# A change to a kernel

A Trainium2 kernel in raw Bass. Each change is traced through the code before it is run; then its result is given, and at the end why.

## The inputs

From the reference program:

~~~python
D_MODEL = 1024
BATCH = 1
SEQ = 256
DEPTH = 2
HEAD_DIM = 64
H_SB = 4
H_FOX = 4
H_MLA = 4
H_DIL = 4
N_HEADS_OUT = H_SB + H_FOX + H_MLA + H_DIL
D_MIX = N_HEADS_OUT * HEAD_DIM
Q_BLOCK = 128
ROPE_THETA = 10000.0
MLA_Q_LORA = 256
MLA_KV_LORA = 128
MLA_NOPE = 64
MLA_ROPE = 32
MLA_V = HEAD_DIM
DIL_BRANCHES = ((128, 1), (512, 4), (2048, 16))
N_BR = len(DIL_BRANCHES)
N_SB = 3 * H_SB * HEAD_DIM
N_FOX = 3 * H_FOX * HEAD_DIM + H_FOX
N_MLA = MLA_Q_LORA + MLA_KV_LORA + MLA_ROPE
N_DIL = 3 * N_BR * H_DIL * HEAD_DIM
N_IN = N_SB + N_FOX + N_MLA + N_DIL
N_GROUPS = 4
EXPERTS_PER_GROUP = 4
N_EXPERTS = N_GROUPS * EXPERTS_PER_GROUP
TOP_K = 2
D_EXPERT = 512
MOE_BLOCK = 256
LN_EPS = 1e-5
RMS_EPS = 1e-6
D_FF = ((8 * D_MODEL // 3 + 127) // 128) * 128
FFN_HALF = 0.5
N_SUB = 3
ML_HEADS = 4
ML_QK = D_MODEL // 2
ML_V = D_MODEL
ML_DK = ML_QK // ML_HEADS
ML_DV = ML_V // ML_HEADS
ML_CHUNK = 64
ML_IN = 2 * ML_QK + 2 * ML_V + 2 * ML_HEADS
MB_EXPAND = 2
MB_GROUPS = 4
def setup_inputs(seed=0):
    out = dict(first_inputs(seed))
    for name, value in second_inputs(seed + 1).items():
        if name != "x":
            out[name + "_2"] = value
    return out
def setup_inputs(seed=0):
    import zlib
    import numpy as np
    out = dict(_drawn_inputs(seed))
    spreads = {}
    factors = {'b_forget': 3.361,
     'g_cq': 7.152,
     'g_ckv': 5.346,
     'g_head': 4.293,
     'b_group': 8.0,
     'b_expert': 8.0,
     'mb_conv_b_2': 8.0,
     'mb_D_2': 3.714}
    for name, (base, spread) in spreads.items():
        noise = np.random.default_rng([zlib.crc32(name.encode()), seed]).standard_normal(out[name].shape)
        drawn = base * np.exp(spread * noise) if base else spread * noise
        out[name] = __import__('jax').numpy.asarray(drawn.astype(out[name].dtype))
    for name, factor in factors.items():
        out[name] = (out[name] * factor).astype(out[name].dtype)
    return out
~~~

## The kernel

This version passes the check below. Parts that the changes do not touch are left out, as marked.

~~~python
from contextlib import ExitStack, contextmanager
import math
import numpy as np
import concourse.bass as bass
from concourse import mybir
F32 = mybir.dt.float32
F32R = mybir.dt.float32r
ALU = mybir.AluOpType
ACT = mybir.ActivationFunctionType
AX = mybir.AxisListType.X
P = 128
RAW = 3
SPLIT = 2
PIECE = 2048
NEG = -1e30
LOG1P_SERIES_BELOW = 0.03
class Tally:
    def __init__(self):
        self.count, self.around = 0, []
    def at(self, more=0, times=1, per=1):
        value = times * ((self.count + more) // per)
# ... lines 22 to 24 left out
    def add(self, n=1):
        self.count += n
TALLIES = ("raw", "piece", "proj", "tr_act", "tr_dve", "turn", "row", "y", "mlp", "pe_step",
           "act_step", "dve_step", "head", "group", "gathered", "block", "even", "odd", "fixed", "chunk", "ada", "over", "root", "stick")
class Tallies:
    def __init__(self):
        self.raw, self.piece, self.proj = Tally(), Tally(), Tally()
# ... lines 32 to 36 left out
        self.pe_step, self.act_step, self.dve_step = Tally(), Tally(), Tally()
        self.all = (self.raw, self.piece, self.proj, self.tr_act, self.tr_dve, self.turn, self.row,
                    self.y, self.mlp, self.pe_step, self.act_step, self.dve_step, self.head, self.group,
# ... lines 40 to 46 left out
    def add(self, **more):
        for name, n in more.items():
            self.all[TALLIES.index(name)].add(n)
    @contextmanager
    def loop(self, engine, n, per):
        before = self.counts()
# ... lines 53 to 147 left out
def build(nc, A, out):
    S, D = A["x"].shape[1:]
    L = A["w_in"].shape[0]
    NT = S // P
    KD = D // P
    E, FE = A["w1"].shape[1], A["w1"].shape[3]
# ... lines 154 to 164 left out
    with ctx:
# ... lines 166 to 193 left out
        K4 = 4 * KD * S
        XTh = at("XTh", [P, KD, S], F32R, wide_at)
        XTl = at("XTl", [P, KD, S], F32R, wide_at + K4)
        OTh = at("OTh", [P, KD, S], F32R, feat_at)
        OTl = at("OTl", [P, KD, S], F32R, feat_at + K4)
        OT = [at(f"OT{part}", [P, KD, S], F32R, proj_at + 4 * part * (N_IN + 4)) for part in range(2)]
        MTh = at("MTh", [P, 2 * KD, S], F32R, feat_at)
        MTl = at("MTl", [P, 2 * KD, S], F32R, proj_at)
# ... lines 202 to 218 left out
        Xh = at("Xh", [P, NT, KD, P], F32R, feat_at + 4 * 4096)
        Xl = at("Xl", [P, NT, KD, P], F32R, Y_at)
# ... lines 221 to 234 left out
        c_wide = mid_all[:, 0:KD * 63].rearrange("p (k n) -> p k n", n=63)
# ... lines 236 to 238 left out
        rows = sb("rows", [P, L, D])
# ... lines 240 to 245 left out
        wr_h = ctx.enter_context(nc.sbuf_tensor("wr_h", [P, L, KD, 20], F32R))
        wr_l = ctx.enter_context(nc.sbuf_tensor("wr_l", [P, L, KD, 20], F32R))
# ... lines 248 to 254 left out
        g_cq, g_ckv, g_head = const("g_cq", L, 2), const("g_ckv", L), const("g_head", L, KD)
        ml_norm, mb_norm = const("ml_norm", KD), const("mb_norm", 16)
        conv_w, conv_b = const("conv_w", 4, 24), const("conv_b", 24)
        mb_head, D_skip = const("mb_head", 2, 32), const("D_skip", 16)
        c_feat = sb("c_feat", [P, KD])
# ... lines 260 to 274 left out
        w_router = temp[:, 0:L * KD * 20].rearrange("p (l k n) -> p l k n", l=L, k=KD)
# ... lines 276 to 283 left out
        raw_used = sem("raw_used")
# ... lines 285 to 316 left out
        ada_added = sem("ada_added")
# ... lines 318 to 418 left out
        N_BLOCKS = E + N_OVER
        TAKEN = [(0, 0), (0, 1)]
        for f in range(E - 1):
            TAKEN += [(f + 1, 0), (f + 1, 1), (f, 2)]
        TAKEN += [(E - 1, 2)]
# ... lines 424 to 439 left out
        def split_scalar(act, t, n=PIECE, raw_ahead=0):
# ... lines 441 to 446 left out
        def split_vector(dve, t, n=PIECE, raw_ahead=0):
# ... lines 448 to 467 left out
        def products_ready(eng, t, more=1):
            eng.wait_ge(piece_done, t.piece.at(more + SPLIT))
        KH = KD // 2
# ... lines 471 to 489 left out
        def project_tensor(pe, t, lhs, widths, depth=2, arrived=None, behind=None, narrow=None, single={}, between=None,
                           by_tile=None):
            first = t.piece.count
            for j, n in enumerate(widths):
# ... lines 494 to 497 left out
                for k in range(0 if j in single or (j == 0 and by_tile) else depth):
# ... lines 499 to 516 left out
                if j in single:
                    split_arrived(pe, t)
                    single[j](parts(t, n), 2 * (j % 2)).then_inc(piece_done, 1)
                    t.add(raw=1, piece=1)
                t.add(proj=1)
                if behind:
                    behind(j)
# ... lines 524 to 526 left out
        def project_move(eng, t, split, tt, widths, take, depth=2, behind=None, more=0,
                         single={}, beyond=()):
            first = t.piece.count
            def split_next():
                if not sizes:
                    return
                if t.piece.count + t.ahead - first in beyond:
                    t.add(raw=1)
                    if split is split_vector:
                        eng.wait_ge(raw_used, t.raw.at(RAW + t.ahead))
                split(eng, t, sizes.pop(0))
            sizes = [single.get(j, KH * n) for j, n in enumerate(widths) for _ in range(1 if j in single else depth)]
            sizes = (sizes + [PIECE] * more)[t.ahead:]
            depths = [1 if j in single else depth for j in range(len(widths))]
            for j, n in enumerate(widths):
                depth = depths[j]
                for k in range(depth):
                    split_next()
                    if k == depth - 1:
                        eng.wait_ge(piece_done, t.piece.at(1 + SPLIT + k))
                        take(j, ps[:, 2 * (j % 2) + tt, 0:n]).then_inc(proj_act if tt == 0 else proj_dve, 1)
                for k in range(depth):
                    used(t)
                t.add(proj=1)
                if behind:
                    behind(j)
# ... lines 553 to 670 left out
        def rsqrt_scalar(act, t, n):
# ... lines 672 to 675 left out
            t.add(act_step=1)
# ... lines 677 to 684 left out
        def softplus_vector(dve, t, n):
            u, e, l, s, m, o = (small[:, i, 0:n] for i in (0, 1, 2, 3, 4, 5))
            nc.vector.scalar_tensor_tensor(s, u, -1.0, u, ALU.mult, ALU.max).then_inc(dve_did, 1)
            t.add(dve_step=1, act_step=1)
            dve.wait_ge(act_did, t.act_step.at())
# ... lines 690 to 703 left out
        def softplus_scalar(act, t, n):
# ... lines 705 to 708 left out
            t.add(dve_step=1, act_step=1)
# ... lines 710 to 832 left out
        def mlp_up_tensor(pe, t, n, between=None):
            pieces, blocks = n // 256, n // P
            for m in range(2):
# ... lines 836 to 839 left out
                for i in range(pieces):
                    split_arrived(pe, t)
                    wh, wl = parts(t, n)
                    for f in range(blocks):
                        to = ps[:, 2 * m + f // 2, (f % 2) * S:(f % 2 + 1) * S]
                        columns = slice(f * P, (f + 1) * P)
                        for b in range(KD // pieces):
                            k = i * (KD // pieces) + b
                            last = product(to, (wh[:, b, columns], wl[:, b, columns]), (XTh[:, k, :], XTl[:, k, :]),
                                           start=(i == 0 and b == 0 and f % 2 == 0),
                                           stop=(i == pieces - 1 and b == KD // pieces - 1 and f % 2 == 1))
# ... lines 851 to 925 left out
            nc.vector.tensor_tensor(extra_l[k][:, :], ring[:, j, :], extra_h[k][:, :].bitcast(F32),
                                    ALU.subtract).then_inc(raw_used, 1)
# ... lines 928 to 939 stand in the diff
            by_row = w.rearrange("p k (i h n) -> p k h i n", h=2, n=512)
            for i in range(first, last):
                g, k = i // KD, i % KD
                if g < 4:
                    load_piece(sp, t, by_row[:, k, g % 2, 4 * (g // 2):4 * (g // 2) + 4, :])
                else:
                    load_piece(sp, t, w[:, 2 * k:2 * k + 2, 8 * D:9 * D])
        def ada_tensor(pe, t, first, last):
            for i in range(first, last):
                g, k = i // KD, i % KD
                part = sum(end < i for end in ADA_ENDS)
                opens, closes = i == ADA_STARTS[part], i == ADA_ENDS[part]
                if opens and ADA_BANKS[part] == 7:
# ... lines 953 to 955 left out
                for q in range(4):
# ... lines 957 to 959 left out
                    else:
                        j, m, feature = 1 + q % 2, 2, 2 * k + q // 2
                        start, stop = feature == 0, feature == KD - 1
                    at_column = 31 - ada_row(j, m) % 32
                    done_ = nc.tensor.matmul(ps[32 * j:32 * j + 32, ADA_BANKS[part], :], c_wide[:, feature, at_column:at_column + 32],
                                             piece[:, q, :], start=start, stop=stop)
                done_.then_inc(raw_used, 1)
# ... lines 967 to 969 left out
        def ada_vector(dve, t, l, part, ring_from=0):
            g = ADA_STARTS[part] // KD
            if part == 0:
                dve.wait_ge(raw_used, t.raw.at(RAW + 1))
            else:
                dve.wait_ge(raw_used, t.raw.at(RAW + RING.index(ADA_ENDS[part]) + 1 - ring_from))
            parts_ = [(slice(0, P), g % 2)] if g < 4 else [(slice(32, 64), 0), (slice(64, 96), 1)]
            for where, h in parts_:
                to = rows[where, l, h * 512:(h + 1) * 512]
                last = nc.vector.tensor_tensor(to, to, ps[where, ADA_BANKS[part], :], ALU.add)
            last.then_inc(ada_added, 1)
            t.add(ada=1)
# ... lines 982 to 992 left out
        def stage_scalar(act, t, first=False):
# ... lines 994 to 997 left out
            split_scalar(act, t)
            silu_scalar(act, t, 512)
            for _ in range(5):
                split_scalar(act, t)
# ... lines 1002 to 1004 left out
        def stage_vector(dve, t, first=False):
# ... lines 1006 to 1009 left out
            for _ in range(3):
                split_vector(dve, t)
            h_vector(dve, t, 512, 4)
            for _ in range(3):
                split_vector(dve, t)
# ... lines 1015 to 1039 left out
        def mlp_scalar(act, t, n):
            extra_scalar(act, t, 0, 0)
            split_scalar(act, t, raw_ahead=1)
            silu_scalar(act, t, 512)
            for _ in range(2):
                split_scalar(act, t, raw_ahead=1)
# ... lines 1046 to 1053 left out
            split_scalar(act, t, raw_ahead=1)
# ... lines 1055 to 1060 left out
        def mlp_vector(dve, t, n):
            extra_vector(dve, t, 0, 0, 1)
            split_vector(dve, t, raw_ahead=1)
            split_vector(dve, t, raw_ahead=1)
            h_vector(dve, t, 512, 3)
            split_vector(dve, t, raw_ahead=1)
# ... lines 1067 to 1074 left out
            split_vector(dve, t, raw_ahead=1)
# ... lines 1076 to 1079 left out
            for _ in range(3):
                used(t)
            t.add(mlp=1, raw=2)
# ... lines 1083 to 1092 stand in the diff
                    f, part = TAKEN[u - 4]
                    if part == 0:
                        sp.wait_ge(first_half_used, t.fixed.at(f + 1))
                    elif part == 1:
# ... lines 1097 to 1099 left out
                for m in range(2):
                    if k < 2:
                        w = A[("w1", "w3")[m]][l, e].rearrange("(p j) n -> p j n", j=KD)[:, 4 * k:4 * k + 4, :]
# ... lines 1103 to 1107 left out
            t.add(fixed=E)
# ... lines 1109 to 1151 left out
        def over_pool(pool, l):
# ... lines 1153 to 1159 left out
            for tt in range(NT):
                last = nc.gpsimd.tensor_tensor(Xl[:, tt, :, :], X[:, tt, :].rearrange("p (f j) -> p j f", j=KD),
# ... lines 1162 to 1167 left out
            for o in range(N_OVER):
                for c in range(6):
# ... lines 1170 to 1176 left out
                    pool.indirect_dma_start(over_w[n % 3], None, table,
                                            bass.IndirectOffsetOnAxis(ap=over_row[:, 4 * o + r:4 * o + r + 1], axis=0),
                                            bounds_check=L * E * 256 - 1, oob_is_err=False).then_inc(over_ready[n % 3], 16)
# ... lines 1180 to 1199 left out
        def expert_tensor(pe, t):
            for g, of in enumerate(GROUPS):
# ... lines 1202 to 1206 left out
                for j in range(KD):
# ... lines 1208 to 1220 left out
            def up(f, a):
                u = TAKEN.index((f, a))
# ... lines 1223 to 1225 left out
                for j in range(4 * a, 4 * a + 4):
                    for hf in range(2):
                        c = (j % 4) * 512 + hf * 256
                        last = nc.tensor.matmul(ps[64 * hf:64 * hf + 64, f % 2, :], columns[:, j, :],
                                                w[:, :, c:c + 256], start=(j == 0), stop=(j == KD - 1))
# ... lines 1231 to 1238 left out
            def down(f):
                u = TAKEN.index((f, 2))
# ... lines 1241 to 1253 left out
            def over_up(o, c):
# ... lines 1255 to 1258 left out
                for j in range(4 * a, 4 * a + 4):
                    for hf in range(2):
                        at_ = (j % 4) * 512 + hf * 256
                        last = nc.tensor.matmul(ps[64 * hf:64 * hf + 64, 2 + m, 0:256], columns[:, j, :],
                                                over_w[n % 3][:, at_:at_ + 256], start=(j == 0), stop=(j == KD - 1))
# ... lines 1264 to 1289 left out
            for f in range(E):
                o = f // 2
                shared, opens = o < N_OVER, f % 2 == 0
                if f + 1 < E:
# ... lines 1294 to 1296 left out
                if f + 1 < E:
# ... lines 1298 to 1307 left out
                if f + 1 < E:
# ... lines 1309 to 1311 left out
            t.add(block=N_BLOCKS, even=8, odd=8, fixed=E, chunk=6 * N_OVER, over=N_OVER)
            pe.wait_ge(y_moved, t.fixed.at())
            pe.wait_ge(over_y_moved, t.over.at())
        def expert_scalar(act, t):
# ... lines 1316 to 1340 left out
            def over_store(o):
# ... lines 1342 to 1346 left out
                r = 64 * (E + o)
# ... lines 1348 to 1351 left out
            for f in range(E):
# ... lines 1353 to 1355 left out
                if f + 1 < E:
# ... lines 1357 to 1360 left out
            t.add(block=N_BLOCKS, even=8, odd=8, fixed=E, chunk=6 * N_OVER, over=N_OVER)
            split_ahead(act, t, split_scalar)
        def expert_vector(dve, t, l, first, second):
# ... lines 1364 to 1378 left out
                    dve.wait_ge(gather_to_dve, t.gathered.at(4 * g + i + 1))
                    nc.vector.tensor_copy(XG[GROUPS[g]][:, 2 * i + 1, 0:n], ps[:, 3, 0:n]).then_inc(gather_dve, 1)
            choose_slots(0)
# ... lines 1382 to 1388 stand in the diff
            t.add(group=3, gathered=12)
            nc.vector.tensor_scalar(Y[:, :, :], X[:, :, :], ALPHA, None, ALU.mult)
            def hidden(f):
# ... lines 1392 to 1401 left out
            for f in range(E):
# ... lines 1403 to 1407 left out
                if f + 1 < E:
# ... lines 1409 to 1414 left out
                if f + 1 < E:
                    turned_hidden(f + 1)
            t.add(block=N_BLOCKS, even=8, odd=8, fixed=E, chunk=6 * N_OVER, over=N_OVER)
            split_ahead(dve, t, split_vector)
# ... lines 1419 to 1448 left out
        W_IN = [512, 512, 512, 420, 512, 512, 384, 512, 512, 384, 384]
        W_AT = [0, DIL, DIL + 512, FOX + 768, DIL + 1024, 512, None, None, 1024, DIL + 1536, DIL + 1920]
        UQ, UKV = 6, 7
# ... lines 1452 to 1454 left out
        def attention_sync(sp, t, l):
            w, of_latents = A["w_in"][l], {UQ: A["w_uq"][l], UKV: A["w_ukv"][l]}
            unit = 0
            for j, n in enumerate(W_IN):
# ... lines 1459 to 1462 left out
                for piece in pieces:
                    if unit - 2 in ADA_UNITS:
                        i = ADA_UNITS.index(unit - 2)
                        ada_sync(sp, t, l, i, i + 1)
                    load_piece(sp, t, blocks_of(piece))
                    unit += 1
                t.add(proj=1)
# ... lines 1470 to 1476 stand in the diff
                else:
                    ada_sync(sp, t, l, x, x + 1)
# ... lines 1479 to 1499 left out
        def take_in(tt):
            move = nc.scalar.copy if tt == 0 else nc.vector.tensor_copy
            def take(j, src):
                if j in (UQ, UKV):
                    return move((q_mla if j == UQ else kv)[:, tt, :], src)
                return move(proj[:, tt, W_AT[j]:W_AT[j] + W_IN[j]], src)
            return take
        def attention_prepare_tensor(pe, t):
# ... lines 1508 to 1536 left out
            def behind(j):
# ... lines 1538 to 1556 left out
                elif j == UQ:
# ... lines 1558 to 1560 left out
                elif j == UKV:
# ... lines 1562 to 1569 left out
            def between(u):
                if u in ADA_UNITS:
                    i = ADA_UNITS.index(u)
# ... lines 1573 to 1576 left out
            project_tensor(pe, t, x_lhs, W_IN, by_tile=first_x_tile_arrived, behind=behind, between=between,
                           single={UQ: of_latents(0, 2), UKV: of_latents(2, 1)})
# ... lines 1579 to 1583 left out
        def attention_prepare_scalar(act, t, l):
            def behind(j):
                if j == 3:
# ... lines 1587 to 1594 left out
                    t.add(act_step=1, dve_step=2)
# ... lines 1596 to 1599 left out
                if j == 5:
                    t.add(dve_step=3, root=1)
                    turn_scalar(act, t, latent_blocks(l)[1])
                    t.add(pe_step=1)
# ... lines 1604 to 1610 left out
                    transposed_move_scalar(act, t, input_blocks(4, 8)[1])
                    transposed_move_scalar(act, t, mla_blocks()[1])
            turned_x_scalar(act, t, 0, X_BANKS)
# ... lines 1614 to 1620 stand in the diff
            t.add(pe_step=1, act_step=2, dve_step=5, stick=8)
        def rotate(dve, x1, x2, cos, sin, shape, at=(temp[:, 768:1536], temp[:, 1536:2304])):
            n = int(np.prod(shape[1:]))
# ... lines 1624 to 1639 left out
        def attention_prepare_vector(dve, t, l):
# ... lines 1641 to 1648 left out
            def forget_steps():
# ... lines 1650 to 1660 left out
                t.add(dve_step=2, act_step=1)
# ... lines 1662 to 1679 left out
            def forget_rows():
                dve.wait_ge(pe_did, t.pe_step.at(1))
                t.add(pe_step=1)
# ... lines 1683 to 1714 left out
            def behind(j):
# ... lines 1716 to 1730 left out
                if j == 5:
                    ada_vector(dve, t, l, 0)
# ... lines 1733 to 1735 left out
                elif j == UQ:
                    stick_z(0)
                    stick_z(1)
                elif j == UKV:
# ... lines 1740 to 1745 left out
                elif j == 9:
                    transposed_move_vector(dve, t, input_blocks(4, 8)[1])
                    transposed_move_vector(dve, t, mla_blocks()[1])
                    dve.wait_ge(act_did, t.act_step.at(1))
                    STT(sb_sp, sb_z, 0.0, sb_sp, ALU.max, ALU.add).then_inc(dve_did, 1)
                    t.add(dve_step=1)
            if l == 0:
                turned_x_vector(dve, t, 0, 0, X_BANKS)
                turned_x_vector(dve, t, 0, 1, X_BANKS)
# ... lines 1755 to 1761 stand in the diff
                last = TT(sb_z[:, h, :], sb_z[:, h, :], ps[:, 6 + h % 2, 0:384], ALU.subtract)
                last.then_inc(stick_read, 1)
            dve.drain().then_inc(dve_did, 1)
            t.add(dve_step=1, act_step=2, stick=8)
# ... lines 1766 to 1770 left out
        def stick_tensor(pe, t):
            pe.wait_ge(act_did, t.act_step.at(4))
# ... lines 1773 to 1777 left out
            t.add(pe_step=2, act_step=4, dve_step=11, stick=8)
        def stick_vector(dve, t):
            dve.wait_ge(pe_did, t.pe_step.at(1))
            nc.vector.tensor_copy(heads_out[:, :, 0:4, :],
                                  ps[:, 6, :].rearrange("p (h t d) -> p t h d", h=4, t=NT)).then_inc(dve_did, 1)
            t.add(pe_step=1, dve_step=1)
# ... lines 1784 to 1813 left out
        def ada_in_ring(pe, t, i):
            n = RING.index(i)
            t.add(raw=n)
            pe.wait_ge(raw_used, t.raw.at(RAW))
            ada_tensor(pe, t, i, i + 1)
            t.add(raw=-n - 1)
        def out_split_scalar(act, t, unit):
            split_scalar(act, t, raw_ahead=RING.index(OUT_UNITS[unit]) - t.ahead)
        def out_split_vector(dve, t, unit):
            n = RING.index(OUT_UNITS[unit])
            dve.wait_ge(raw_used, t.raw.at(RAW + n))
            split_vector(dve, t, raw_ahead=n - t.ahead)
        def turned_out(part, b):
            return OT[part][:, b, :]
# ... lines 1828 to 1860 left out
        def softmax_heads_tensor(pe, t):
# ... lines 1862 to 1895 left out
            turn(0)
            for i in range(NH):
                if i % 2 == 0 and i + 4 < NH:
# ... lines 1899 to 1905 stand in the diff
                if i in TURN_AT:
                    pe.wait_ge(dve_did, t.dve_step.at(1))
                    turn_out_tensor(pe, t, TURN_AT.index(i))
            t.add(head=NH)
        def softmax_heads_scalar(act, t, l):
# ... lines 1911 to 1924 left out
            for i in range(NH):
                if i + 1 < NH:
                    exponentials(i + 1)
                if i == NH - 2:
# ... lines 1929 to 1934 stand in the diff
                                         ACT.Square).then_inc(act_did, 1)
                if i in TURN_AT:
                    turn_out_scalar(act, t, TURN_AT.index(i), l)
            t.add(head=NH)
        def softmax_heads_vector(dve, t, l):
# ... lines 1940 to 1970 left out
            def mix_others():
                dve.wait_ge(act_did, t.act_step.at(2))
# ... lines 1973 to 1995 left out
            for i in range(NH):
                if i + 2 < NH:
                    mask(i + 2)
                if i == 0:
# ... lines 2000 to 2009 stand in the diff
                if i == WEIGH_AT:
                    head_roots_vector(dve, t, early, 0, 24)
# ... lines 2012 to 2015 left out
                if i in TURN_AT:
                    turn_out_vector(dve, t, TURN_AT.index(i), l)
            t.add(head=NH)
        def attention_finish_tensor(pe, t, l):
            def unit(n):
                j, k = OUT_UNITS[n]
                pe.wait_ge(raw_used, t.raw.at(RAW + RING.index(OUT_UNITS[n]) + 1))
# ... lines 2023 to 2032 left out
            pe.wait_ge(turned_lo, t.turn.at(1))
            unit(0)
# ... lines 2035 to 2041 stand in the diff
            pe.wait_ge(ada_added, t.ada.at(1))
            t.add(proj=2, act_step=3, dve_step=4, root=2)
        def attention_finish_scalar(act, t, l):
            act.wait_ge(dve_did, t.dve_step.at(3))
            nc.scalar.activation(late_sq, late.rearrange("p t h d -> p t (h d)"), ACT.Square).then_inc(act_did, 1)
            out_split_scalar(act, t, 2)
            turn_out_scalar(act, t, 3, l)
            out_split_scalar(act, t, 3)
# ... lines 2050 to 2053 left out
            t.add(raw=len(RING), piece=4, proj=2, act_step=3, dve_step=4, ada=6, root=2)
        def attention_finish_vector(dve, t, l):
            dve.wait_ge(act_did, t.act_step.at(3))
            head_means_vector(dve, late_sq, 24, 8)
# ... lines 2058 to 2064 stand in the diff
                dve.wait_ge(piece_done, t.piece.at(3 + j + SPLIT))
                nc.vector.scalar_tensor_tensor(Y[:, 1, s], X[:, 1, s], ALPHA, ps[:, 2 * j + 1, :], ALU.mult,
                                               ALU.add).then_inc(proj_dve, 1)
# ... lines 2068 to 2070 left out
            t.add(raw=len(RING), piece=4, proj=2, act_step=3, dve_step=4)
            projected(dve, t)
            nc.vector.scalar_tensor_tensor(Y[:, 0, :], X[:, 0, :], ALPHA, Y[:, 0, :], ALU.mult, ALU.add)
# ... lines 2074 to 2080 stand in the diff
                last = product(ps[0:20, 0, 0:S], (wr_h[:, 0, b, :], wr_l[:, 0, b, :]), (XTh[:, b, :], XTl[:, b, :]),
                               start=(b == 0), stop=(b == KD - 1))
            last.then_inc(pe_did, 1)
            pe.wait_ge(dve_did, t.dve_step.at(1))
            pe.wait_ge(ada_added, t.ada.at(1))
            for tt in range(NT):
# ... lines 2087 to 2095 stand in the diff
            for st in range(NT):
                nc.tensor.matmul(ps[:, 2, 16:32], cum[:, st, P:S], one_hot(st), start=(st == 0), stop=(st == NT - 1))
# ... lines 2098 to 2104 stand in the diff
            g = small[:, 1, 0:8]
            act.wait_ge(dve_did, t.dve_step.at(2))
            nc.scalar.activation(g, g, ACT.Exp).then_inc(act_did, 1)
            d = small[:, 2, 0:2]
            act.wait_ge(dve_did, t.dve_step.at(4))
            nc.scalar.activation(d, d, ACT.Exp).then_inc(act_did, 1)
# ... lines 2111 to 2117 stand in the diff
            gexp, d = view(1, 4), view(2, 1)
            top, first, second = view(3, 1), view(4, 1), view(5, 1)
            group = view(6, 4)
# ... lines 2121 to 2134 left out
            dve.wait_ge(pe_did, t.pe_step.at(1))
            nc.vector.tensor_copy(rowT[0:20, 1, :], ps[0:20, 0, 0:S]).then_inc(dve_did, 1)
            dve.wait_ge(pe_did, t.pe_step.at(2))
# ... lines 2138 to 2144 left out
            dve.wait_ge(act_did, t.act_step.at(1))
# ... lines 2146 to 2164 left out
            dve.wait_ge(act_did, t.act_step.at(2))
# ... lines 2166 to 2172 left out
            dve.wait_ge(pe_did, t.pe_step.at(3))
# ... lines 2174 to 2213 left out
            t.add(pe_step=3, act_step=2, dve_step=4)
# ... lines 2215 to 2249 left out
        def first_layer_tensor(pe, t, l):
            attention_prepare_tensor(pe, t)
            softmax_heads_tensor(pe, t)
# ... lines 2253 to 2259 stand in the diff
            layer_norm_tensor(pe, t, l, LN2G, 2)
        def first_layer_scalar(act, t, l):
            attention_prepare_scalar(act, t, l)
# ... lines 2263 to 2287 left out
        def half_squares_scalar(act, n, tt, h):
            act.wait_ge(half_summed, 4 * FFNS.index(n) + 2 * tt + h + 1)
# ... lines 2290 to 2299 left out
        def norm_pool(pool, what, n, tt):
            at, of = (0 if what == "y" else 2) + tt, NORMS.index((what, n, tt)) + 1
# ... lines 2302 to 2304 left out
        def norm_arrived(dve, what, n, tt):
            dve.wait_ge(norm_ready, NORMS.index((what, n, tt)) + 1)
# ... lines 2307 to 2362 left out
        def mixer_end_scalar(act, t, n, added):
# ... lines 2364 to 2366 left out
            split_scalar(act, t)
            act.wait_ge(x_new, 2 * n + 1)
            squares_scalar(act, X, 0, 2)
            split_scalar(act, t)
# ... lines 2371 to 2378 left out
        def mixer_end_vector(dve, t, n):
# ... lines 2380 to 2383 left out
            split_vector(dve, t)
# ... lines 2385 to 2388 left out
            split_vector(dve, t)
# ... lines 2390 to 2394 left out
        def ffn_end_scalar(act, t, n):
            more = n + 1 < len(SECOND)
            if more:
                split_scalar(act, t)
            half_squares_scalar(act, n, 0, 0)
            half_squares_scalar(act, n, 0, 1)
            if more:
                act.wait_ge(x_new, 2 * n + 1)
                squares_scalar(act, X, 0, 2)
                split_scalar(act, t)
            half_squares_scalar(act, n, 1, 0)
            half_squares_scalar(act, n, 1, 1)
            if more:
# ... lines 2408 to 2411 left out
        def gated_half_vector(dve, n, tt, h):
            if h == 0:
                dve.wait_ge(half_squared, 2 * FFNS.index(n) + tt + 1)
            else:
                dve.wait_ge(squared, NORMS.index(("y", n, tt)) + 1)
            columns = slice(512 * h, 512 * (h + 1))
            nc.vector.tensor_tensor(carried[:, tt, columns], ps[:, 4 + 2 * tt + h, :], post[:, columns], ALU.mult)
        def ffn_end_vector(dve, t, n):
            more = n + 1 < len(SECOND)
            if more:
                split_vector(dve, t)
# ... lines 2423 to 2426 left out
            if more:
# ... lines 2428 to 2430 left out
                split_vector(dve, t)
            gated_half_vector(dve, n, 1, 0)
            gated_half_vector(dve, n, 1, 1)
            if more:
                turned_x_vector(dve, t, 0, 0, Y_BANKS)
            added_vector(dve, n, 1)
            if more:
# ... lines 2438 to 2475 left out
        def mlstm_tensor(pe, t):
# ... lines 2477 to 2484 left out
            def moved(more=1):
                pe.wait_ge(proj_act, t.proj.at(more))
                pe.wait_ge(proj_dve, t.proj.at(more))
# ... lines 2488 to 2585 left out
            def o_turn(part):
                if part:
                    pe.wait_ge(o_turned_out, 2)
                for i in range(2):
                    for tt in range(NT):
                        last = nc.tensor.transpose(ps[:, 5, i * S + tt * P:i * S + (tt + 1) * P],
                                                   columns(6)(2 * part + i, tt), ident[:, :])
                last.then_inc(o_turned, 1)
            def behind(j):
# ... lines 2595 to 2607 left out
            project_tensor(pe, t, x_lhs, ML_X, by_tile=x_tile_arrived, behind=behind, narrow=ML_G)
# ... lines 2609 to 2635 left out
            t.add(pe_step=3, dve_step=5, act_step=2)
# ... lines 2637 to 2643 left out
        def mlstm_scalar(act, t):
# ... lines 2645 to 2649 left out
            def behind(j):
# ... lines 2651 to 2658 left out
            def split_next():
                split_scalar(act, t)
# ... lines 2661 to 2686 left out
            project_move(act, t, split_scalar, 0, ML_X, take, behind=behind, more=2)
# ... lines 2688 to 2701 left out
            for part in range(2):
                sigmoid(2 * part, 2 + part)
# ... lines 2704 to 2711 left out
            for part in range(2):
                act.wait_ge(o_turned, 2 + part)
                sigmoid(4 + 2 * part, 5)
                act.wait_ge(o_sig, 3 + part)
# ... lines 2716 to 2722 left out
            t.add(pe_step=3, dve_step=4, act_step=1)
        def mlstm_vector(dve, t):
            TT, TS, STT = nc.vector.tensor_tensor, nc.vector.tensor_scalar, nc.vector.scalar_tensor_tensor
            def gate_steps():
                dve.wait_ge(pe_did, t.pe_step.at(1))
# ... lines 2728 to 2736 left out
            def gate_differences():
                dve.wait_ge(pe_did, t.pe_step.at(2))
# ... lines 2739 to 2742 left out
            def running_maxima():
                dve.wait_ge(pe_did, t.pe_step.at(3))
# ... lines 2745 to 2751 left out
            def behind(j):
# ... lines 2753 to 2767 left out
            def split_next():
                split_vector(dve, t)
# ... lines 2770 to 2795 left out
            def roots_of_heads():
                dve.drain()
                STT(ml_den, ml_den, -1.0, ml_den, ALU.mult, ALU.max)
                dve.wait_ge(act_did, t.act_step.at())
# ... lines 2800 to 2832 left out
            project_move(dve, t, split_vector, 1, ML_X, take, behind=behind, more=2)
            t.first = t.piece.count
            t.add(pe_step=3, dve_step=3)
# ... lines 2836 to 2850 left out
            t.add(dve_step=1, act_step=1)
# ... lines 2852 to 2897 left out
        pair_at = lambda name: 4 + 2 * (PAIRS.index(name) % 2)
# ... lines 2899 to 2903 left out
        def side_free(pe, name):
            if SIDE.index(name):
                pe.wait_ge(side_used, SIDE.index(name))
        def pair_free(pe, name):
            v = PAIRS.index(name)
            if v >= 2:
                pe.wait_ge(pair_used[v % 2], v // 2)
        def pair_done(instruction, name):
            instruction.then_inc(pair_used[PAIRS.index(name) % 2], 1)
# ... lines 2913 to 2924 left out
        def mamba_tensor(pe, t):
# ... lines 2926 to 2966 left out
            def turn_z(q, part, bank):
                pe.wait_ge(proj_act, t.proj.at(z_first + 2 + q - t.proj.count))
                pe.wait_ge(proj_dve, t.proj.at(z_first + 2 + q - t.proj.count))
                for i in range(2):
                    for tt in range(NT):
                        last = nc.tensor.transpose(ps[:, bank, i * S + tt * P:i * S + (tt + 1) * P],
                                                   z_staged(q)[:, tt, (2 * part + i) * P:(2 * part + i + 1) * P],
                                                   ident[:, :])
                last.then_inc(z_turned, 1)
            def half_unit(i, tt):
# ... lines 2977 to 2979 left out
                if i < 8:
                    k, bank, lhs, first, done_ = i % 2, 0, x_lhs, i % 2 == 0, i % 2 == 1
                    if first:
                        pe.wait_ge((proj_act, proj_dve)[tt], t.proj.at(1))
                else:
                    k, bank, lhs, first, done_ = (i - 8) // 2, out_banks(i), m_lhs, True, True
# ... lines 2986 to 2993 left out
                for b in range(KH):
                    last = product(ps[:, bank + tt, :], lhs(k * KH + b, tt), (wh[:, b, :], wl[:, b, :]),
                                   start=(first and b == 0), stop=(done_ and b == KH - 1))
# ... lines 2997 to 3006 left out
            def behind(j):
# ... lines 3008 to 3017 left out
            project_tensor(pe, t, x_lhs, MB_X, by_tile=x_tile_arrived, behind=behind)
# ... lines 3019 to 3057 left out
            def square_sums(p):
                pe.wait_ge(sq_ready, p + 1)
                if p == 0:
                    pe.wait_ge(side_used, SIDE.index("xs3") + 1)
# ... lines 3062 to 3092 left out
            t.add(pe_step=1, act_step=2, dve_step=2)
        def mamba_take(eng, tt):
            move = nc.scalar.copy if tt == 0 else nc.vector.tensor_copy
            def take(j, src):
                if j == DT:
                    return move(tok32(dt_tok)[:, tt, :], src)
                u = chunk_of.index(j)
# ... lines 3100 to 3121 left out
        def mamba_scalar(act, t):
# ... lines 3123 to 3138 left out
            def behind(j):
                if j == DT:
# ... lines 3141 to 3143 left out
                    t.add(act_step=1)
                elif j > DT:
                    first_tap(j - 2)
            def split_next():
                split_scalar(act, t)
                used(t)
            def early_z(q):
                for part in range(2):
                    act.wait_ge(z_turned, 2 * q + part + 1)
                    last = nc.scalar.activation(zT[:, 4 * q + 2 * part:4 * q + 2 * part + 2, :].rearrange("p b s -> p (b s)"),
                                                ps[:, 6 + part, :], ACT.Silu)
                last.then_inc(z_moved, 1)
            project_move(act, t, split_scalar, 0, MB_X[:-1], mamba_take(act, 0), behind=behind, more=2)
            t.add(pe_step=1, dve_step=1)
# ... lines 3158 to 3194 left out
            def z_out(q, part):
                act.wait_ge(z_turned, 2 * q + part + 1)
                nc.scalar.copy(zT[:, 4 * q + 2 * part:4 * q + 2 * part + 2, :].rearrange("p b s -> p (b s)"),
# ... lines 3198 to 3222 left out
        def mamba_vector(dve, t):
# ... lines 3224 to 3238 left out
            def step_sizes():
# ... lines 3240 to 3244 left out
                t.add(act_step=1)
                dve.wait_ge(act_did, t.act_step.at())
# ... lines 3247 to 3252 left out
            def sums():
                b = pair_at("sums")
                dve.wait_ge(pe_did, t.pe_step.at(1))
                t.add(pe_step=1)
# ... lines 3257 to 3274 left out
            def behind(j):
# ... lines 3276 to 3282 left out
            def split_next():
                split_vector(dve, t)
                used(t)
            project_move(dve, t, split_vector, 1, MB_X[:-1], mamba_take(dve, 1), behind=behind, more=2)
# ... lines 3287 to 3381 left out
        def loads():
            return [
                (rope64[:, :, :], A["c_rope64"]), (rope32[:, :, :], A["c_rope32"]), (consts[:, :], A["c_small"]),
                (masks[:, :, :], A["c_masks"]), (cum[:, :, :], A["c_cum"]), (later[:, :], A["c_later"]),
                (temp[:, 0:L * KD * 20], A["c_router"]), (rows[0:4, :, :], A["c_norms"]),
# ... lines 3387 to 3391 left out
        SECOND = [(l, s) for l in range(L) for s in range(3)]
# ... lines 3393 to 3441 left out
        def _(pe):
# ... lines 3443 to 3445 left out
            t.add(dve_step=2, act_step=1)
# ... lines 3447 to 3462 left out
        def _(act):
# ... lines 3464 to 3466 left out
            act.dma_start(c_feat[:, :], A["c_2"][0].rearrange("(p j) -> p j", j=KD)).then_inc(c_loaded, 16)
# ... lines 3468 to 3474 left out
            t.add(act_step=1)
            split_scalar(act, t)
# ... lines 3477 to 3492 left out
        def _(dve):
# ... lines 3494 to 3499 left out
            t.add(dve_step=2, act_step=1)
            split_vector(dve, t)
# ... lines 3502 to 3517 left out
def kernel(**inputs):
# ... lines 3519 to 3522 left out
    A = {name: nc.dram_tensor(f"in_{name}", a.shape, F32, kind="ExternalInput").ap()
# ... lines 3524 to 3528 left out
~~~

## The check

Each version is built for the chip and then run in the instruction-level simulator with its race detector on. The run must end, and the outputs must be finite and agree with the reference within bounds. A version can fail by a data race, a semaphore race, a deadlock, NaN or inf, wrong values, a read of memory that it has not written, or a refusal by the build. The simulator fills memory that was never written with NaN and refuses most reads of bytes that still belong to an earlier tile. The race detector takes semaphore waits and drains, with what follows from them, as order. Queue order serves between TensorE's matmuls and transposes, except in the row-tile case below; on another engine it does not order a compute instruction's write after an earlier compute instruction's read, whatever the distance. It also counts as data races, when nothing orders them, two engines on one PSUM bank and 32-partition quadrant, reads included; two matmuls from different row tiles of one tiling mode into one bank and quadrant; and two Pool instructions in which different Q7 cores both read or both write the same 16 partitions, the cores being counted from each operand's start partition. A wait on an engine's compute instruction covers its earlier compute instructions. Most reads of SBUF or PSUM bytes last written under another tensor's name are refused, padding included.

## Change 1, to the kernel above

~~~diff
--- before.py
+++ after.py
@@ -928,12 +928,13 @@
         ADA_PIECES = 36
         def ada_row(j, m):
             return 32 * j + m + (19 if j == 0 else 0)
-        ADA_UNITS, ADA_IN_HEADS = range(4, 12), 28
+        ADA_UNITS = range(4, 12)
         ADA_FIRST = len(ADA_UNITS)
-        RING = [(0, 0), (1, 0)] + list(range(8, 28)) + [(0, 1), 28, (1, 1)] + list(range(29, 36))
-        ADA_ENDS, ADA_BANKS = (7, 15, 23, 28, 31, 35), (7, 7, 7, 7, 1, 5)
+        ADA_HEADS, SPLIT_HEAD = [i for i in range(20) if i % 4 < 3], 7
+        RING = [(0, 0)] + list(range(8, 14)) + [(1, 0)] + list(range(14, 23)) + [(0, 1), 23, (1, 1)] + list(range(24, 36))
+        ADA_ENDS, ADA_BANKS = (7, 15, 23, 26, 31, 35), (7, 7, 7, 1, 5, 4)
         ADA_STARTS = (0,) + tuple(i + 1 for i in ADA_ENDS[:-1])
-        BEHIND_OUTPUT = 35
+        BEHIND_OUTPUT = 27
         OUT_UNITS = [x for x in RING if isinstance(x, tuple)]
         def ada_sync(sp, t, l, first, last):
             w = A["ada_w_2"][l].rearrange("(p k) n -> p k n", k=KD)
@@ -1083,10 +1084,9 @@
         def expert_sync(sp, t, l):
             sp.wait_ge(piece_done, t.piece.at(SPLIT))
             sp.dma_start(kv_all[:, 0:512], A["c_slot"]).then_inc(slots_ready, 16)
-            for u in [2, 3, 0, 1] + list(range(4, 3 * E)):
-                if u == 3:
-                    ada_sync(sp, t, l, BEHIND_OUTPUT, BEHIND_OUTPUT + 1)
-                elif u == 0:
+            for u in [2, 0, 1, 3] + list(range(4, 3 * E)):
+                if u == 0:
+                    ada_sync(sp, t, l, BEHIND_OUTPUT, ADA_PIECES)
                     sp.wait_ge(raw_used, t.raw.at(RAW))
                 e, k = TAKEN[u]
                 if u > 3:
@@ -1382,7 +1382,8 @@
             choose_slots(1)
             over_vector(dve, t, l)
             move(0)
-            ada_vector(dve, t, l, 5, ring_from=len(RING))
+            for part in (4, 5):
+                ada_vector(dve, t, l, part, ring_from=len(RING))
             choose_slots(2)
             move(1)
             move(2)
@@ -1470,7 +1471,7 @@
             w = A["w_out"][l]
             for x in RING:
                 if x == BEHIND_OUTPUT:
-                    continue
+                    break
                 if x in OUT_UNITS:
                     j, k = x
                     load_piece(sp, t, blocks_of(w[k * KH * P:(k + 1) * KH * P, j * 512:(j + 1) * 512]))
@@ -1614,7 +1615,7 @@
             if l == 0:
                 split_scalar(act, t)
             turned_x_scalar(act, t, 1, X_BANKS)
-            project_move(act, t, split_scalar, 0, W_IN, take_in(0), behind=behind, more=2, single={UQ: 768, UKV: 512},
+            project_move(act, t, split_scalar, 0, W_IN, take_in(0), behind=behind, more=1, single={UQ: 768, UKV: 512},
                          beyond=[u + 2 for u in ADA_UNITS])
             act.wait_ge(dve_did, t.dve_step.at(4))
             nc.scalar.activation(sb_z, sb_z, ACT.Exp).then_inc(act_did, 1)
@@ -1755,7 +1756,7 @@
                 split_vector(dve, t)
                 turned_x_vector(dve, t, 1, 0, X_BANKS)
                 turned_x_vector(dve, t, 1, 1, X_BANKS)
-            project_move(dve, t, split_vector, 1, W_IN, take_in(1), behind=behind, more=2, single={UQ: 768, UKV: 512},
+            project_move(dve, t, split_vector, 1, W_IN, take_in(1), behind=behind, more=1, single={UQ: 768, UKV: 512},
                          beyond=[u + 2 for u in ADA_UNITS])
             for h in range(4):
                 dve.wait_ge(stick_ready, t.stick.at(5 + h))
@@ -1899,7 +1900,8 @@
                     scores(i // 2 + 2)
                 if i + 1 < NH:
                     turn(i + 1)
-                ada_in_ring(pe, t, ADA_FIRST + i)
+                if i in ADA_HEADS:
+                    ada_in_ring(pe, t, ADA_FIRST + ADA_HEADS.index(i))
                 if i == 0:
                     stick_tensor(pe, t)
                 output(i)
@@ -1929,6 +1931,8 @@
                     act.wait_ge(dve_did, t.dve_step.at(2))
                     nc.scalar.activation(lse[:, 0:3, :], lse[:, 0:3, :], ACT.Exp).then_inc(act_did, 1)
                 move(i)
+                if i == SPLIT_HEAD - 1:
+                    out_split_scalar(act, t, 1)
                 if i == SQUARE_AT:
                     act.wait_ge(output_used, t.head.at(8))
                     nc.scalar.activation(early_sq, early.rearrange("p t h d -> p t (h d)"),
@@ -2000,10 +2004,11 @@
                     stick_vector(dve, t)
                 if i == NH - 1:
                     mix_others()
+                if i == SPLIT_HEAD:
+                    out_split_vector(dve, t, 1)
                 use(i)
-                done_ = ADA_FIRST + i + 1
-                if done_ % KD == 0:
-                    ada_vector(dve, t, l, done_ // KD - 1)
+                if i in ADA_HEADS and ADA_FIRST + ADA_HEADS.index(i) == ADA_ENDS[1]:
+                    ada_vector(dve, t, l, 1)
                 if i == SUM_AT:
                     dve.wait_ge(act_did, t.act_step.at(1))
                     head_means_vector(dve, early_sq, 0, 24)
@@ -2035,7 +2040,7 @@
             unit(1)
             pe.wait_ge(dve_did, t.dve_step.at(4))
             turn_out_tensor(pe, t, 3)
-            ada_in_ring(pe, t, 28)
+            ada_in_ring(pe, t, 23)
             pe.wait_ge(turned_lo, t.turn.at(2))
             unit(2)
             unit(3)
@@ -2058,7 +2063,7 @@
             head_roots_vector(dve, t, late, 24, 8)
             out_split_vector(dve, t, 2)
             turn_out_vector(dve, t, 3, l)
-            ada_vector(dve, t, l, 3)
+            ada_vector(dve, t, l, 2)
             out_split_vector(dve, t, 3)
             def take(j):
                 s = slice(j * 512, (j + 1) * 512)
@@ -2074,7 +2079,7 @@
         o_lhs = lambda b, tt: (OTh[:, b, tt * P:(tt + 1) * P], OTl[:, b, tt * P:(tt + 1) * P])
         def route_tensor(pe, t, l):
             turn_x_tensor(pe, t)
-            ada_in_ring(pe, t, 32)
+            ada_in_ring(pe, t, 27)
             pe.wait_ge(turned_lo, t.turn.at(2))
             pe.wait_ge(params_ready, t.block.at(N_BLOCKS, per=N_BLOCKS))
             for b in range(KD):
@@ -2087,9 +2092,8 @@
                 last = nc.tensor.matmul(ps[:, 1, 20 * tt:20 * tt + 20], rowT[0:20, 1, tt * P:(tt + 1) * P],
                                         ident[0:20, 0:20], start=True, stop=True)
             last.then_inc(pe_did, 1)
-            for i in (33, 34, 35):
+            for i in range(28, 32):
                 ada_in_ring(pe, t, i)
-            t.add(raw=len(RING))
             pe.wait_ge(dve_did, t.dve_step.at(3))
             one_hot = lambda st: route[:, 16 * st:16 * st + 16]
             nc.tensor.matmul(ps[:, 2, 0:16], cum[:, 0, 0:P], one_hot(0), start=True, stop=True)
@@ -2098,7 +2102,9 @@
             for st in range(NT):
                 last = nc.tensor.matmul(ps[:, 2, 32:48], ones[:, :], one_hot(st), start=(st == 0), stop=(st == NT - 1))
             last.then_inc(pe_did, 1)
-            t.add(pe_step=3, act_step=2, dve_step=4)
+            for i in range(32, ADA_PIECES):
+                ada_in_ring(pe, t, i)
+            t.add(raw=len(RING), pe_step=3, act_step=2, dve_step=4)
         def route_scalar(act, t):
             turn_x_scalar(act, t)
             nc.scalar.copy(Xh[:, :, :, :], X[:, :, :].rearrange("p t (f j) -> p t j f", j=KD)).then_inc(xh_ready, 1)
@@ -2111,7 +2117,7 @@
             t.add(pe_step=3, act_step=2, dve_step=4)
         def route_vector(dve, t, l):
             turn_x_vector(dve, t)
-            ada_vector(dve, t, l, 4, ring_from=len(RING))
+            ada_vector(dve, t, l, 3, ring_from=len(RING))
             view = lambda i, n: small[:, i, 0:NT * n].rearrange("p (t n) -> p t n", t=NT)
             lg = view(0, 20)
             glog, elog = lg[:, :, 0:4], lg[:, :, 4:20]
@@ -2253,7 +2259,7 @@
             attention_finish_tensor(pe, t, l)
             layer_norm_tensor(pe, t, l, LN1G, 1)
             pe.wait_ge(proj_dve, t.proj.at())
-            for i in (29, 30, 31):
+            for i in (24, 25, 26):
                 ada_in_ring(pe, t, i)
             route_tensor(pe, t, l)
             expert_tensor(pe, t)
~~~

### Trace

1. The hunks, in the diff's order.
 - Tables: `ADA_HEADS`, `SPLIT_HEAD = 7`, new `RING`, `ADA_ENDS`, `ADA_BANKS` (parts 3, 4, 5 in banks 1, 5, 4), `BEHIND_OUTPUT = 27`.
 - `expert_sync`: loads 27..35 before u = 0; order [2,0,1,3].
 - `expert_vector`: adds parts 4 and 5.
 - `attention_sync`: `break` at 27.
 - Both `project_move` calls: `more=1`.
 - Heads, tensor: ada pieces only in `ADA_HEADS`.
 - Heads, scalar and vector: output unit 1 split at heads 6 and 7; only part 1 added there.
 - Finish: piece 23 for 28, part 2 for part 3.
 - Route: 27, 28..31 and 32..35 for 32 and 33..35; the last four and the raw tally move behind the counting matmuls; vector adds part 3.
 - `first_layer_tensor`: 24..26 for 29..31.

2. Ring arithmetic. Old length: 2 + 20 + 3 + 7 = 32. New: 1 + 6 + 1 + 9 + 3 + 12 = 32. `ADA_HEADS` holds 0,1,2,4,5,6,8,9,10,12,13,14,16,17,18, fifteen heads, so pieces 8..22. Indices: (0,0) 0; 8..13 at 1..6; (1,0) 7; 14..22 at 8..16; (0,1) 17; 23 at 18; (1,1) 19; 24..35 at 20..31. Every piece is consumed once: heads 8..22, finish 23, after the norm 24..26, route 27..35. `OUT_UNITS` keeps its order. The loader has 8..26 in attention and `ada_sync(..., BEHIND_OUTPUT, ADA_PIECES)` for the rest, in ring order. The counts agree.

3. Part boundaries. Starts become 0, 8, 16, 24, 27, 32. `g = ADA_STARTS[part] // KD` gives 0, 1, 2, 3, 3, 4, so parts 3 and 4 both add the second half of g = 3, as the old 24/29 division did. Part 5 is g = 4, whose `start = feature == 0` falls on 32 and stop on 35; its two row slices match j = 1 and 2.

4. Does `more=1` leave a correct lead? Units number 9·2 + 2 = 20. The list has 20 + 1 entries less `t.ahead`; with two already ahead it holds 19. The twentieth call meets `if not sizes: return`. One split, that of (0,0), stays ahead. `beyond` is 6..13, unaffected. Later, `out_split_vector(dve, t, 1)` has n = 7 and raw_ahead 7 - 1 = 6; unit 2 then has 17 - 2 = 15. The sum `ahead + raw_ahead` hits the ring index each time.

5. Could splitting unit 1 amid the heads deadlock? The vector engine at head 7 waits `raw_used` for indices 0..6; index 6 is piece 13, consumed by TensorE at head `ADA_HEADS[5]` = 6. ScalarE's half comes after `move(6)`, needing nothing later than earlier heads. TensorE next touches the ring with piece 14 at head 8, where `ada_in_ring` waits for all eight previous uses, the vector split included. That split precedes `use(7)`, so it does not need head 8's output. `mask(9)` needs scores pair 4, issued at TensorE's i = 4. The loader needs index 4 freed (head 4) for index 7. No cycle appears.

6. Is `raw_used` still unambiguous with two engines raising it? TensorE's 13 comes before the vector engine's increment because of `dve.wait_ge(raw_used, t.raw.at(RAW + n))`; 14 comes after it through `t.add(raw=n)` and the wait at RAW. The same chain holds at 22, (0,1), 23, (1,1), 24, so increments alternate under waits.

7. Bank 7 between parts 1 and 2. Piece 15 is `ADA_HEADS[7]` = head 9, and the vector condition 8 + 7 == 15 fires at i = 9 after `use(9)`. Piece 16 opens at head 10. TensorE needs part 1 added by then; it has already issued output(9), so the vector engine can get there. The old pair was heads 7 and 8, the same distance. Part 2 closes with 23 in finish, and `ada_vector(dve, t, l, 2)` waits index 18 + 1 uses, after the vector engine's own split of (0,1). That closes.

8. Do the unchanged `ada_added` waits still fit? The update of TensorE's `ada` tally is left out. Reading it from the passing version, finish waited for 4 additions after four closed parts and route for 5 after five closed (32 open): `at(1)` then means "all closed parts". That matches `piece.at(SPLIT)` and `raw.at(RAW)`, where an offset marks all earlier uses. The new code has three closed at finish (part 2 added there) and four at route (part 3, bank 1, added at the start of `route_vector`). Both targets are reachable, and the second protects bank 1 before the 20-column transposes into `ps[:, 1, ...]`. A row of six per layer remains, as `ada=6` on ScalarE says.

9. Banks 5 and 4. Piece 27 enters bank 5 where 32 did, directly after `turn_x_tensor`. Piece 32 enters bank 4 after `pe.wait_ge(turned_lo, t.turn.at(2))`, so the turned X has left PSUM whichever banks it took. The printed routing matmuls use banks 0, 1 and 2. Both banks are read in `expert_vector` before `choose_slots(2)`. Does TensorE overwrite them first? Printed expert writes use `f % 2` and `2 + m`, and the vector engine reads gather bank 3; the down banks, among others, are left out. The last group's gather needs slots chosen after those adds, which orders later TensorE work behind the reads if all gathers come first, as the loop over `GROUPS` stands.

10. Loader order. u = 2 has no new wait; then nine pieces stream, then `raw_used` at all uses, then u = 0, 1, 3. TensorE's 27..35 wait on none of those weights. No cycle. Does 2,0,1,3 upset a shared count? The completion semaphores are left out; the old order 2,3,0,1 already differed from use order, which suggests one semaphore per slot.

11. The moved pieces 32..35 now follow `last.then_inc(pe_did, 1)`. The vector engine's third wait therefore no longer covers their reads. What do they read? `c_wide`, in `mid_all`, needed again by layer 1, and raw slots. The loader's reuse of raw slots is held by `raw_used`; part 5's read waits `raw_used` with `RING.index(35) + 1 - 32` = 0, all uses. Whether Pool's `over_w` shares raw bytes is left out; nothing printed shows it. `t.add(raw=len(RING), ...)` comes after all four, so their indices stay right, and `dve_step.at(3)` stands before the tally moves.

12. `rows` additions: part 4 rewrites 512..1023 on all partitions in the expert phase; the LN2 read follows `pe.wait_ge(y_moved, t.fixed.at())`, which the vector engine's later work precedes only after the adds if it raises it. The LN1 read follows the finish wait on part 2.

13. Weighing: nothing printed fails. The riskiest new access is bank 4 by pieces 32..35, closed on entry by the `turned_lo` wait and on exit by the adds before `choose_slots(2)`. Remaining doubt lies in hidden overlays after the third `pe_did`. The forecast is a pass.

Verdict before the run: it passes the check (chance of passing: 77 in 100).

### Result

The version failed with a data race.

~~~text
RaceCondition: Single-core race (core 0)
READ(rows) without proper synchronization with prior op WRITE(rows) which is DVE instruction #380, but this READ is only synchronized with DVE instructions through #378.
Prior Instruction I-14422 : DVE TensorTensor wait:S[raw_used]>=59 out=[dt.float32@rows_set+512:[[2048, 128], [1, 512]]] in=[dt.float32@rows_set+512:[[2048, 128], [1, 512]], dt.float32@ps_set+2560:[[4096, 128], [1, 512]]] op=AluOpType.add  update:S[ada_added]++1
Current Instruction I-14425 : DVE TensorTensor out=[dt.float32@rows_set+131584:[[2048, 32], [1, 512]]] in=[dt.float32@rows_set+131584:[[2048, 32], [1, 512]], dt.float32@ps_set+264192:[[4096, 32], [1, 512]]] op=AluOpType.add  update:S[ada_added]++1
~~~

## Trying a fix

DVE #380 writes `rows` at offset 512, all 128 partitions, columns 512..1023, from `ps` offset 2560 = 5 * 512, bank 5: part 4. The refused read is at 131584 = 64 * 2048 + 512, partitions 64..95 and the same columns, with `ps` column 264192 - 64 * 4096 = 2048, bank 4: the second slice of part 5. The new loop `for part in (4, 5):` puts both additions back to back; formerly one stood in `route_vector`. Part 5's `raw_used` wait orders TensorE's pieces, not part 4's vector write, so order reaches only #378. The repair must complete part 4's write before part 5 reads it. A drain between them does so without another semaphore count. Parts 0 to 3 are added at separate places, and no other printed place joins two.

~~~diff
--- before.py
+++ after.py
@@ -1383,6 +1383,7 @@
             over_vector(dve, t, l)
             move(0)
-            for part in (4, 5):
-                ada_vector(dve, t, l, part, ring_from=len(RING))
+            ada_vector(dve, t, l, 4, ring_from=len(RING))
+            dve.drain()
+            ada_vector(dve, t, l, 5, ring_from=len(RING))
             choose_slots(2)
             move(1)
~~~

The drain finishes #380 before either slice of part 5 reads `rows`, and the race detector takes drains as order. It raises no semaphore, takes no space and waits only for earlier vector work, so no tally or cycle changes. What remains is a fault that this one hid: the bank 4 and 5 accesses in the expert phase, or the pieces moved behind the third `pe_did`. The printed waits appear to cover both, so a pass is likelier. Chance of passing: 79 in 100.

The patched version passed the check.

The run confirms that order between the additions of parts 4 and 5 was enough for this check; the patched version was not run on a chip. The drain cures the fault and keeps every part of the change. That bank 4 and the moved pieces are safe rests on this one run of the whole version.

## Why change 1 failed

The rule is the check's: on the vector engine, queue order does not cover a read of bytes that an earlier instruction wrote. Before the change, part 4 stood in `route_vector` and part 5 in `expert_vector`, with waits such as `dve.wait_ge(act_did, t.act_step.at(2))` between. The Trainium skill's Vector page agrees on the rule, but measures one intervening operation as enough, and its hold model stops part 5's start-quadrant change until part 4 finishes. A chip would likely be unharmed (not run).

The trace in hindsight. Step 12 went wrong. It says "part 4 rewrites 512..1023 on all partitions in the expert phase" and then looks only at the later norms as readers. Step 3 had already noted that part 4 adds the second half and that part 5's "two row slices match j = 1 and 2", but the two were never laid over each other, although `nc.vector.tensor_tensor(to, to, ...)` reads what it rewrites.

Step 11 computed part 5's `raw_used` wait as all uses and took it as protection for the PSUM read, which it is; whether it ordered the vector engine behind its own previous write was not asked. Step 13's "nothing printed fails" was therefore false: both additions and the one wait between them are printed, and it put the remaining doubt in bank 4 and in hidden overlays instead.

The counts in steps 2 to 8 (32 ring entries, 20 units, head 9 for piece 15) hold on recounting.

To carry over. When a change takes away the work between two vector instructions, of which the later reads what the earlier may write (a read-modify-write addition reads its own output), intersect their partition and column ranges and look for a drain or a wait that follows from the earlier write; a wait on TensorE's progress need not be one.
